# A change to a kernel

A Trainium2 kernel in Tile. Each change is traced through the code before it is run; then its result is given, and at the end why.

## The inputs

From the reference program:

~~~python
D_MODEL = 1024
BATCH = 1
SEQ = 256
DEPTH = 1
DEC_BATCH = 1
DEC_SEQ = 256
PAST_LEN = 128
N_META = 16
SSM_HEADS = 16
SSM_HEAD_DIM = 64
D_SSM = SSM_HEADS * SSM_HEAD_DIM
SSM_GROUPS = 2
HEADS_PER_GROUP = SSM_HEADS // SSM_GROUPS
D_STATE = 128
D_CONV = 5
D_CONV_CH = D_SSM + 2 * SSM_GROUPS * D_STATE
CHUNK = 128
META_PAD = CHUNK - N_META
MLA_HEADS = 8
QK_NOPE_DIM = 64
QK_ROPE_DIM = 32
V_HEAD_DIM = 64
Q_LORA_RANK = 384
KV_LORA_RANK = 256
D_ATTN = MLA_HEADS * V_HEAD_DIM
ROPE_THETA = 10000.0
Q_BLOCK = 128
D_MIX = D_SSM + D_ATTN
SPLIT_Z = D_SSM
SPLIT_XBC = SPLIT_Z + D_CONV_CH
SPLIT_DT = SPLIT_XBC + 2 * SSM_HEADS
SPLIT_CQ = SPLIT_DT + Q_LORA_RANK
SPLIT_CKV = SPLIT_CQ + KV_LORA_RANK
D_IN_PROJ = SPLIT_CKV + QK_ROPE_DIM
PEER_HEADS = 8
N_KEYS = 128
N_EXPERTS = N_KEYS * N_KEYS
PEER_TOPK = 16
D_KEY = 256
D_SUBKEY = D_KEY // 2
PEER_BLOCK = 256
DEEPNORM_ALPHA = (2.0 * DEPTH) ** 0.25
DEEPNORM_BETA = (8.0 * DEPTH) ** -0.25
EPS = 1e-5
~~~

The reference program's inputs, by name, type and shape:

~~~text
x_prompt: float32 [1, 256, 1024]
x_sample: float32 [1, 256, 1024]
meta_tokens: float32 [16, 1024]
ln_in_g: float32 [1024]
ln_in_b: float32 [1024]
w_in: float32 [1, 1024, 3264]
conv_w: float32 [1, 5, 1536]
conv_b: float32 [1, 1536]
dt_bias_fwd: float32 [1, 16]
dt_bias_bwd: float32 [1, 16]
a_log_fwd: float32 [1, 16]
a_log_bwd: float32 [1, 16]
d_skip: float32 [1, 16]
ssm_norm_g: float32 [1, 1024]
q_norm_g: float32 [1, 384]
w_uq: float32 [1, 384, 768]
kv_norm_g: float32 [1, 256]
w_ukv: float32 [1, 256, 1024]
attn_norm_g: float32 [1, 512]
w_out: float32 [1, 1536, 1024]
ln1_g: float32 [1, 1024]
ln1_b: float32 [1, 1024]
peer_w_query: float32 [1, 1024, 2048]
peer_sub_keys: float32 [1, 2, 8, 128, 128]
peer_u: float32 [1, 16384, 1024]
peer_v: float32 [1, 16384, 1024]
ln2_g: float32 [1, 1024]
ln2_b: float32 [1, 1024]
~~~

## The kernel

This version passes the check below. Parts that the changes do not touch are left out, as marked.

~~~python
import math
from contextlib import ExitStack
import concourse.bass as bass
import concourse.tile as tile
from concourse import mybir
F32 = mybir.dt.float32
F32R = mybir.dt.float32r
I32 = mybir.dt.int32
F16 = mybir.dt.float16
U32 = mybir.dt.uint32
AF = mybir.ActivationFunctionType
OP = mybir.AluOpType
AX = mybir.AxisListType
PSUM = bass.MemoryType.PSUM
D = 1024
NM = 16
L = 272
T = 256
HS = 16
HA = 8
KEYS = 128
TOPK = 16
EPS = 1e-5
ALPHA = 2.0 ** 0.25
NCAND = 80
BIG = -3.0e38
GT = 0
ND = 384
GSC = 2.0 ** 14
LAG = 24
TC = {"schedule_with_timeline_sim": True}
GRATE = 2.1
GSTART = 1000
NAT = 3
HP = 400
G_ACT = (1,)
G_POOL = (0,)
TILES = ((0, 16), (16, 128), (144, 128))
def build(ctx, tc, i, o):
    nc = tc.nc
    const = ctx.enter_context(tc.tile_pool(name="const", bufs=1))
    small = ctx.enter_context(tc.tile_pool(name="small", bufs=2))
    dram = ctx.enter_context(tc.tile_pool(name="dram", bufs=1, space=bass.MemoryType.DRAM))
    wst = ctx.enter_context(tc.tile_pool(name="wst", bufs=2))
    blk = ctx.enter_context(tc.tile_pool(name="blk", bufs=1))
    def pool(name, bufs, side="left", space=None):
        kw = {"space": space} if space is not None else {"side": side}
        return tc.tile_pool(name=name, bufs=bufs, reuse_waits="tile", **kw)
    def bcast_row(ap, n):
        return bass.AP(tensor=ap.tensor, offset=ap.offset, ap=[[0, 128], [1, n]])
    def cload(name, shape, src):
        t = const.tile(shape, F32, name=name)
        nc.scalar.dma_start(t, src)
        return t
    ln = ExitStack()
    s1 = ExitStack()
    ph = s1.enter_context(pool("ph", 1, "right"))
    phw = s1.enter_context(pool("phw", 3, "right"))
    pha = ln.enter_context(pool("pha", 1))
    lnp = ln.enter_context(pool("lnp", 2))
    lning = lnp.tile([128, D], F32, name="lning", bufs=1)
    nc.scalar.dma_start(lning, bcast_row(i["ln_in_g"], D))
    lninb = lnp.tile([128, D], F32, name="lninb", bufs=1)
    nc.scalar.dma_start(lninb, bcast_row(i["ln_in_b"], D))
    mats = cload("mats", [128, 3, 128], i["mats"])
    ident, TI, TE = mats[:, 0], mats[:, 1], mats[:, 2]
    chans = cload("chans", [128, 89], i["chans"])
    chalf = chans[:, :72]
    nc.vector.tensor_scalar(chalf, chalf, 0.5, None, op0=OP.mult)
    convp = chalf.rearrange("p (u c) -> p u c", u=12)
    gq, gkv, gssm, gattn = chans[:, 72:75], chans[:, 75:77], chans[:, 77:85], chans[:, 85:89]
    rope = cload("rope", [128, L], i["rope"])
    dtb = cload("dtb", [128, 32], bcast_row(i["dt_bias"], 32))
    aneg = cload("aneg", [128, 32], bcast_row(i["a_log"], 32))
    dskip = cload("dskip", [128, HS], bcast_row(i["d_skip"], HS))
    notTI = const.tile([128, 128], F32, name="notTI")
    notTE = const.tile([128, 128], F32, name="notTE")
    nc.gpsimd.tensor_scalar(notTI, TI, -1.0, 1.0, op0=OP.mult, op1=OP.add)
    nc.gpsimd.tensor_scalar(notTE, TE, -1.0, 1.0, op0=OP.mult, op1=OP.add)
    ones = const.tile([128, 128], F32, name="ones")
    nc.vector.memset(ones, 1.0)
    eps = const.tile([128, 1], F32, name="eps")
    nc.vector.memset(eps, EPS)
    hd = [dram.tile([128, D], F32, name=f"hd{t}") for t in range(4)]
    zd = [dram.tile([128, D], F32, name=f"zd{t}") for t in range(4)]
    x1d = [dram.tile([128, D], F32, name=f"x1d{t}") for t in range(4)]
    gd = dram.tile([ND // 16, 128, 2048], F32, name="gd")
    def stream(src, n, lo_eng, own=None):
        p, x, nb, W = (own, "a", 1, 512) if own else (wst, "w", 2, 1024)
        raw = p.tile([128, W], F32, name=x + "raw", bufs=2)
        nc.sync.dma_start(raw[:, :n], src)
        hi = p.tile([128, W], F32R, name=x + "hi", bufs=nb)
        lo = p.tile([128, W], F32R, name=x + "lo", bufs=nb)
        nc.scalar.copy(hi[:, :n], raw[:, :n])
        lo_eng.tensor_tensor(lo[:, :n], raw[:, :n], hi[:, :n], op=OP.subtract)
        return hi[:, :n], lo[:, :n]
    def mm3(out, parts, n_done=0, n_all=None):
        n_all = n_all or 3 * len(parts)
        n = n_done
        for ah, al, bh, bl in parts:
            for a, b in ((ah, bh), (ah, bl), (al, bh)):
                nc.tensor.matmul(out, a, b, start=(n == 0), stop=(n == n_all - 1))
                n += 1
    def rstd_of(out, ms, P, scale):
        w = small.tile([128, 3], F32, name="nr")
        v, t, y = w[:P, 0:1], w[:P, 1:2], w[:P, 2:3]
        nc.vector.tensor_scalar(v, ms, scale, EPS, op0=OP.mult, op1=OP.add)
        nc.vector.tensor_single_scalar(t.bitcast(I32), v.bitcast(I32), 1, op=OP.logical_shift_right)
        nc.vector.tensor_scalar(y.bitcast(I32), t.bitcast(I32), -1.0, float(0x5F3759DF), op0=OP.mult, op1=OP.add)
        for it in range(3):
            nc.vector.scalar_tensor_tensor(t, y, v, y, op0=OP.mult, op1=OP.mult)
            nc.vector.tensor_scalar(t, t, -0.5, 1.5, op0=OP.mult, op1=OP.add)
            nc.vector.tensor_tensor(out if it == 2 else y, y, t, op=OP.mult)
    def layer_norm(dst, x, P, g, b):
        st = small.tile([128, 2, 6], F32, name="ln_st")
        mv = small.tile([128, 2], F32, name="ln_mv")
        rs = small.tile([128, 1], F32, name="ln_rs")
        for c in range(2):
            nc.vector.bn_stats(st[:P, c], x[:P, c * 512:(c + 1) * 512])
        nc.vector.bn_aggr(mv[:P], st[:P])
        rstd_of(rs[:P], mv[:P, 1:2], P, 1.0)
        nc.vector.tensor_scalar(dst[:P], x[:P], mv[:P, 0:1], rs[:P], op0=OP.subtract, op1=OP.mult)
        nc.vector.tensor_tensor(dst[:P], dst[:P], g[:P], op=OP.mult)
        nc.gpsimd.tensor_tensor(dst[:P], dst[:P], b[:P], op=OP.add)
    def transpose_split(pt, src, P, k0, dsts):
        for j in range(4):
            nc.tensor.transpose(pt[:, j, :P], src[:P, (k0 + j) * 128:(k0 + j + 1) * 128], ident[:P, :P])
        for hi, lo in dsts:
            nc.scalar.copy(hi, pt[:, :, :P])
            nc.vector.tensor_tensor(lo, pt[:, :, :P], hi, op=OP.subtract)
    def transpose_gain(pt, src, k0, dst, g):
        for j in range(4):
            nc.tensor.transpose(pt[:, j], src[:, (k0 + j) * 128:(k0 + j + 1) * 128], ident)
        nc.vector.tensor_tensor(dst, pt, g.to_broadcast([128, 4, 128]), op=OP.mult)
    def blk_tile(shape):
        return blk.tile(shape, F32, name="blk", bufs=4)
    xbc = [blk_tile([128, 12, L]) for _ in range(2)]
    yn = [blk_tile([128, 12, T]) for _ in range(2)]
    misc = [const.tile([128, L], F32, name=f"misc{s}") for s in range(2)]
    s2 = ExitStack()
    pp = s2.enter_context(pool("pp", 1, space=PSUM))
    def pm():
        return pp.tile([128, 512], F32, name="mm", bufs=3)
    def at():
        return pp.tile([128, 512], F32, name="at", bufs=NAT)
    def sa():
        return pp.tile([128, 512], F32, name="sa", bufs=5 - NAT)
    def quad(p):
        return p.rearrange("p (a b) -> p a b", a=4)
    hT = [(q.tile([128, 8, L], F32R, name=f"hTh{s}"), q.tile([128, 8, L], F32R, name=f"hTl{s}"))
          for s, q in ((0, pha), (1, ph))]
    cqkv = {}
    def ln_in(ts):
        for t in ts:
            P = NM if t < 0 else 128
            x = lnp.tile([128, D], F32, name="xin")
            nc.sync.dma_start(x[:P], i["meta"] if t < 0 else i[f"x{t // 2}"][(t % 2) * 128:(t % 2 + 1) * 128])
            h = lnp.tile([128, D], F32, name="hln")
            layer_norm(h, x, P, lning, lninb)
            if t >= 0:
                nc.sync.dma_start(hd[t], h)
            for k0 in (0, 4):
                if t < 0:
                    d = [(hT[s][0][:, k0:k0 + 4, :NM], hT[s][1][:, k0:k0 + 4, :NM]) for s in range(2)]
                else:
                    c0 = NM + (t % 2) * 128
                    d = [(hT[t // 2][0][:, k0:k0 + 4, c0:c0 + 128], hT[t // 2][1][:, k0:k0 + 4, c0:c0 + 128])]
                transpose_split(quad(at()), h, P, k0, d)
            yield 1
    md = s1.enter_context(pool("md", 1, "right"))
    mw = s1.enter_context(pool("mw", 2, "right"))
    def A_LO():
        return nc.vector
    def mla(s):
        C = cqkv[s]
        cn_hi = md.tile([128, 5, L], F32R, name="cn_hi")
        cn_lo = md.tile([128, 5, L], F32R, name="cn_lo")
        rs = []
        for a, b in ((0, 3), (3, 5)):
            pst = pm()
            for k in range(a, b):
                sq = mw.tile([128, L], F32, name="sq", bufs=3)
                nc.scalar.activation(sq, C[:, k], AF.Square)
                nc.tensor.matmul(pst[:, :L], ones, sq, start=(k == a), stop=(k == b - 1))
            r = mw.tile([128, L], F32, name="sq", bufs=3)
            nc.scalar.activation(r, pst[:, :L], AF.Sqrt, bias=eps, scale=1.0 / (128 * (b - a)))
            rs.append(r)
        for a, b, g, r in ((0, 3, gq, rs[0]), (3, 5, gkv, rs[1])):
            nc.vector.reciprocal(r, r)
            for k in range(a, b):
                nc.vector.scalar_tensor_tensor(C[:, k], C[:, k], g[:, k - a:k - a + 1], r, op0=OP.mult, op1=OP.mult)
            nc.scalar.copy(cn_hi[:, a:b], C[:, a:b])
            nc.gpsimd.tensor_tensor(cn_lo[:, a:b], C[:, a:b], cn_hi[:, a:b], op=OP.subtract)
        yield 1
        kT = md.tile([96, HA, L], F32, name="kT")
        V = md.tile([96, 3, 512], F32, name="V")
        kr = mw.tile([32, 3, L], F32, name="qr", bufs=1)
        nc.vector.tensor_tensor(kr[:, 0], misc[s][64:96], rope[64:96], op=OP.mult)
        nc.vector.tensor_tensor(kr[:, 1], misc[s][96:128], rope[96:128], op=OP.mult)
        nc.vector.tensor_tensor(kr[:, 2], kr[:, 0], kr[:, 1], op=OP.add)
        nc.vector.tensor_copy(kT[64:96], kr[:, 2, None, :].to_broadcast([32, HA, L]))
        for h in range(HA):
            if h % 2 == 0:
                khi, klo = stream(i["w_uk"][h // 2], 512, A_LO(), mw)
                khi = khi.rearrange("p (h k m) -> p h k m", h=2, k=2)
                klo = klo.rearrange("p (h k m) -> p h k m", h=2, k=2)
            pk = pm()
            mm3(pk[:, :L], [(khi[:, h % 2, k], klo[:, h % 2, k], cn_hi[:, 3 + k], cn_lo[:, 3 + k]) for k in range(2)])
            nc.scalar.copy(kT[0:64, h], pk[0:64, :L])
            if h == 3:
                yield 1
        for n in range(2):
            vhi, vlo = stream(i["w_uv"][n], 512, A_LO(), mw)
            vhi = vhi.rearrange("p (k m) -> p k m", k=2)
            vlo = vlo.rearrange("p (k m) -> p k m", k=2)
            for j, (c0, P) in enumerate(((0, 96), (96, 96), (192, 80))):
                pv = pm()[:, :256]
                mm3(pv[:P], [(cn_hi[:, 3 + k, c0:c0 + P], cn_lo[:, 3 + k, c0:c0 + P], vhi[:, k], vlo[:, k])
                             for k in range(2)])
                nc.scalar.copy(V[:P, j, n * 256:(n + 1) * 256], pv[:P])
        yield 1
        ob = [mw.tile([128, 512], F32, name="ob") for _ in range(2)]
        sc = 1.0 / math.sqrt(96.0)
        for h in range(HA):
            qhi, qlo = stream(i["w_uq"][h], 384, A_LO(), mw)
            qhi = qhi.rearrange("p (k m) -> p k m", k=3)
            qlo = qlo.rearrange("p (k m) -> p k m", k=3)
            pq = pm()
            mm3(pq[:, :T], [(qhi[:, k], qlo[:, k], cn_hi[:, k, NM:], cn_lo[:, k, NM:]) for k in range(3)])
            qT = mw.tile([96, T], F32, name="qT")
            nc.scalar.copy(qT[0:64], pq[0:64, :T])
            qr = mw.tile([32, 3, L], F32, name="qr", bufs=1)[:, :2, :T]
            nc.vector.tensor_tensor(qr[:, 0], pq[64:96, :T], rope[64:96, NM:], op=OP.mult)
            nc.vector.tensor_tensor(qr[:, 1], pq[96:128, :T], rope[96:128, NM:], op=OP.mult)
            nc.vector.tensor_tensor(qT[64:96], qr[:, 0], qr[:, 1], op=OP.add)
            for t in range(2):
                ps = at()
                nc.tensor.matmul(ps[:, :L], qT[:, t * 128:(t + 1) * 128], kT[:, h], start=True, stop=True)
                mx = small.tile([128, 2], F32, name="mx")
                nc.vector.tensor_reduce(mx[:, 0:1], ps[:, :L], axis=AX.X, op=OP.max)
                nc.vector.tensor_scalar(mx[:, 0:1], mx[:, 0:1], -sc, None, op0=OP.mult)
                Pm = mw.tile([128, 288], F32, name="Pm")
# ... lines 243 to 247 left out
                PT = mw.tile([96, 3, 128], F32, name="PT")
                nc.vector.tensor_copy(PT, p2[:96, :384].rearrange("p (a b) -> p a b", a=3))
                rv = small.tile([128, 1], F32, name="rv")
# ... lines 251 to 256 left out
        for t in range(2):
            jk = mw.tile([128, 512], F16, name="sq", bufs=3)
            r = small.tile([128, 1], F32, name="mlr")
# ... lines 260 to 264 left out
    def win(s):
        H, Lo = hT[s]
        for u in (12, 13, 14, 15, 16, 17, 8, 9, 10, 11, 0, 1, 2, 3, 4, 5, 6, 7):
            hi, lo = stream(i["w_in"][u], 1024, nc.gpsimd)
            hi = hi.rearrange("p (k m) -> p k m", k=8)
            lo = lo.rearrange("p (k m) -> p k m", k=8)
            pt = pm()[:, :L]
            mm3(pt, [(hi[:, k], lo[:, k], H[:, k], Lo[:, k]) for k in range(8)])
            if u < 12:
                cv = phw.tile([128, L], F32, name="cv")
                w = convp[:, u]
                nc.scalar.activation(cv, pt, AF.Identity, bias=w[:, 5:6], scale=w[:, 2:3])
                for j in (0, 1, 3, 4):
                    a, b = max(0, 2 - j), L - max(0, j - 2)
                    nc.vector.scalar_tensor_tensor(cv[:, a:b], pt[:, a + j - 2:b + j - 2], w[:, j:j + 1],
                                                   cv[:, a:b], op0=OP.mult, op1=OP.add)
                th = phw.tile([128, L], F32, name="th", bufs=2)
                nc.scalar.activation(th, cv, AF.Tanh)
                nc.vector.scalar_tensor_tensor(xbc[s][:, u], th, 1.0, cv, op0=OP.add, op1=OP.mult)
            elif u == 12:
                nc.scalar.copy(misc[s], pt)
            else:
                if u == 13:
                    cqkv[s] = ph.tile([128, 5, L], F32, name="cqkv")
                nc.scalar.copy(cqkv[s][:, u - 13], pt)
            yield 1
        for c in range(4):
            w = []
            for kh in range(2):
                hi, lo = stream(i["w_z"][2 * c + kh], 1024, nc.gpsimd)
                w.append((hi.rearrange("p (k m) -> p k m", k=4), lo.rearrange("p (k m) -> p k m", k=4)))
            for t in range(2):
                sl = slice(NM + t * 128, NM + (t + 1) * 128)
                pz = pm()[:, :256]
                mm3(pz, [(H[:, k, sl], Lo[:, k, sl], w[k // 4][0][:, k % 4], w[k // 4][1][:, k % 4])
                         for k in range(8)])
                th = phw.tile([128, L], F32, name="th", bufs=2)[:, :256]
                nc.scalar.activation(th, pz, AF.Tanh, scale=0.5)
                zt = phw.tile([128, L], F32, name="cv")[:, :256]
                nc.vector.scalar_tensor_tensor(zt, th, 1.0, pz, op0=OP.add, op1=OP.mult)
                nc.sync.dma_start(zd[2 * s + t][:, c * 256:(c + 1) * 256], zt)
                yield 1
    def step(gen, n=1):
        for _ in range(n):
            if next(gen, None) is None:
                return False
        return True
    def mix(main, *others):
        acc = [0.0] * len(others)
        n = 0
        for _ in main:
            for q, (g, rate) in enumerate(others):
                acc[q] += rate
                while acc[q] >= 1.0:
                    acc[q] -= 1.0
                    step(g)
    sst = ExitStack()
    ss_p = []
    def ssd(s):
        sd, sw = ss_p
        X = xbc[s]
        dt = sd.tile([128, 3, 32], F32, name="dt")
        dA = sd.tile([128, 3, 32], F32, name="dA")
        nc.gpsimd.memset(dt, 0.0)
        pt = sa()
        for j, (c0, P) in enumerate(TILES):
            nc.tensor.transpose(pt[:P, j * 32:(j + 1) * 32], misc[s][0:32, c0:c0 + P], ident[:32, :32])
            nc.vector.tensor_tensor(dt[:P, j], pt[:P, j * 32:(j + 1) * 32], dtb[:P], op=OP.add)
        e = sw.tile([128, 512], F32, name="xs_s")[:, :384].rearrange("p (a b) -> p a b", a=4)
# ... lines 334 to 353 left out
        rows = sw.tile([128, 512], F32, name="A2", bufs=1)[:HS]
        nc.scalar.copy(rows, pr[:HS])
        rd = dram.tile([HS, 512], F32, name=f"rd{s}")
# ... lines 357 to 362 left out
        cs = sd.tile([128, 8, 32], F32, name="cs")
        ex = sd.tile([128, 8, 32], F32, name="ex")
# ... lines 365 to 370 left out
        ex0 = sd.tile([NM, 2, 32], F32, name="ex0")
        nc.scalar.activation(ex0, pc0[:NM, :64].rearrange("p (a b) -> p a b", a=2), AF.Exp)
        xw = sd.tile([128, 4, HS], F32, name="xw")
# ... lines 374 to 377 left out
        yg = [sd.tile([128, D], F32, name=f"y{j}") for j in range(2)]
        ss = small.tile([128, 2, 2], F32, name="ss")
        for g in range(2):
            Bt, Ct = X[:, 8 + g], X[:, 10 + g]
            raw, mf, mb = [], {}, {}
            for j, (c0, P) in enumerate(TILES):
                pb = sa()
                nc.tensor.matmul(pb[:P, :256], Bt[:, c0:c0 + P], Ct[:, NM:], start=True, stop=True)
                r = sw.tile([128, 256], F32, name=f"cb{j}", bufs=1)
                nc.scalar.copy(r[:P], pb[:P, :256])
                raw.append(r)
                if j:
                    dcol = slice((j - 1) * 128, j * 128)
                    mf[j] = sw.tile([128, 128], F32, name=f"mf{j}", bufs=1)
                    mb[j] = sw.tile([128, 128], F32, name=f"mb{j}", bufs=1)
# ... lines 393 to 395 left out
            for j, (c0, P) in enumerate(TILES):
# ... lines 397 to 399 left out
                xx = sw.tile([128, 512], F32, name=f"xt{j}", bufs=1)
# ... lines 401 to 403 left out
            def scaled(j, w):
                P = TILES[j][1]
                t = sw.tile([128, 512], F32, name="xs_s")
                nc.gpsimd.tensor_tensor(t[:P].rearrange("p (h d) -> p h d", h=8),
                                        xt[j][:P].rearrange("p (h d) -> p h d", h=8),
                                        w[:P, hs, None].to_broadcast([P, 8, 64]), op=OP.mult)
                return t
            for j in (1, 2):
                dcol = slice((j - 1) * 128, j * 128)
                pd = sa()
                for q in range(2):
                    R = sw.tile([128, 4, 2, 128], F32, name="R", bufs=1)
# ... lines 416 to 418 left out
                    A = sw.tile([128, 4, 128], F32, name="A")
                    A2 = quad(sw.tile([128, 512], F32, name="A2", bufs=1))
                    Dm = sw.tile([128, 4, 128], F32, name="Dm")
# ... lines 422 to 445 left out
                t2 = sw.tile([128, 512], F32, name="t2")
# ... lines 447 to 453 left out
                if j == 1:
# ... lines 455 to 457 left out
                    t3 = sw.tile([128, 512], F32, name="t2")
# ... lines 459 to 463 left out
                zt = sw.tile([128, 512], F32, name="t2")
                nc.sync.dma_start(zt, zd[2 * s + j - 1][:, g * 512:(g + 1) * 512])
                nc.vector.scalar_tensor_tensor(y, y, 0.5, zt, op0=OP.mult, op1=OP.mult)
                jk = sw.tile([128, 512], F16, name="jk", bufs=1)
                nc.scalar.activation(jk, y, AF.Square, accum_out=ss[:, j - 1, g:g + 1])
                yield 1
        for j in range(2):
            r = small.tile([128, 1], F32, name="ssr")
# ... lines 472 to 474 left out
            for k0 in (0, 4):
                transpose_gain(quad(sa()), yg[j], k0,
                               yn[s][:, k0:k0 + 4, j * 128:(j + 1) * 128], gssm[:, k0:k0 + 4, None])
        yield 1
    lq = {}
    def wout(s):
        lp = lq["lp"]
        h = [lp.tile([128, D], F32, name="hres", bufs=2) for _ in range(2)]
        for t in range(2):
            nc.sync.dma_start(h[t], hd[2 * s + t])
        for c in range(2):
            cl = slice(c * 512, (c + 1) * 512)
            acc = [pm() for t in range(2)]
            for n, k in enumerate((8, 9, 10, 11, 0, 1, 2, 3, 4, 5, 6, 7)):
                if n % 2 == 0:
                    hi, lo = stream(i["w_out"][c, (k // 2)], 1024, nc.gpsimd if n % 4 else nc.vector)
                yh = lp.tile([128, T], F32R, name="yh", bufs=2)
                yl = lp.tile([128, T], F32R, name="yl", bufs=2)
                nc.scalar.copy(yh, yn[s][:, k])
                nc.vector.tensor_tensor(yl, yn[s][:, k], yh, op=OP.subtract)
                kl = slice((k % 2) * 512, (k % 2 + 1) * 512)
                for t in range(2):
                    tl = slice(t * 128, (t + 1) * 128)
                    mm3(acc[t], [(yh[:, tl], yl[:, tl], hi[:, kl], lo[:, kl])], n_done=3 * n, n_all=36)
                yield 1
            with tc.high_priority(offset=HP):
                for t in range(2):
                    nc.vector.scalar_tensor_tensor(h[t][:, cl], h[t][:, cl], ALPHA, acc[t], op0=OP.mult, op1=OP.add)
        for t in range(2):
            with tc.high_priority(offset=HP):
                layer_norm(h[t], h[t], 128, lq["g"], lq["b"])
                nc.sync.dma_start(x1d[2 * s + t], h[t])
                c0 = (2 * s + t) * 128
                for k0 in (0, 4):
                    transpose_split(quad(at()), h[t], 128, k0,
                                    [(x1T_hi[:, k0:k0 + 4, c0:c0 + 128], x1T_lo[:, k0:k0 + 4, c0:c0 + 128])])
            yield 1
    def queries(s):
        for hh in range(16):
            key = rt2.tile([128, 128], F32, name="key")
            nc.sync.dma_start(key, i["keysT"][:, hh])
            hi, lo = stream(i["w_q"][hh], 1024, nc.gpsimd)
            hi = hi.rearrange("p (k m) -> p k m", k=8)
            lo = lo.rearrange("p (k m) -> p k m", k=8)
            pq = pm()[:, :T]
            sl = slice(s * T, (s + 1) * T)
            mm3(pq, [(hi[:, k], lo[:, k], x1T_hi[:, k, sl], x1T_lo[:, k, sl]) for k in range(8)])
            qs = rt2.tile([128, T], F32, name="qs")
            nc.scalar.copy(qs, pq)
            psc = quad(at())
            for t in range(2):
                nc.tensor.matmul(psc[:, t], qs[:, t * 128:(t + 1) * 128], key, start=True, stop=True)
            for t in range(2):
                S = psc[:, t]
                v, ix = tv[2 * s + t][:, hh], ti[2 * s + t][:, hh]
                nc.vector.max(v[:, 0:8], S)
                nc.vector.max_index(ix[:, 0:8], v[:, 0:8], S)
                S2 = rt2.tile([128, 128], F32, name="S2")
                nc.vector.match_replace(S2, v[:, 0:8], S, BIG)
                nc.vector.max(v[:, 8:16], S2)
                nc.vector.max_index(ix[:, 8:16], v[:, 8:16], S2)
            yield 1
    slots, bank = {}, {"f": at}
    def route(t):
        V = nc.vector
        v = tv[t].rearrange("p (h a) k -> p h a k", a=2)
        cand = rp.tile([128, 8, NCAND], F32, name="cand")
        c0 = 0
        for a0, na, nb in ((0, 1, 16), (1, 1, 16), (2, 2, 8), (4, 4, 4), (8, 8, 2)):
            V.tensor_tensor(cand[:, :, c0:c0 + 16].rearrange("p h (a b) -> p h a b", a=na),
                            v[:, :, 0, a0:a0 + na, None].to_broadcast([128, 8, na, nb]),
                            v[:, :, 1, None, 0:nb].to_broadcast([128, 8, na, nb]), op=OP.add)
            c0 += 16
        tops = rp.tile([128, 8, 16], F32, name="tops")
        topp = rp.tile([128, 8, 16], U32, name="topp")
        for h in range(8):
            V.max(tops[:, h, 0:8], cand[:, h])
            V.max_index(topp[:, h, 0:8], tops[:, h, 0:8], cand[:, h])
            c2 = rp2.tile([128, NCAND], F32, name="c2")
# ... lines 554 to 561 left out
        sm = small.tile([128, 8], F32, name="sm")
        V.tensor_reduce(sm, sh, axis=AX.X, op=OP.add)
        V.reciprocal(sm, sm)
        ij = rp.tile([128, 3, 128], F32, name="ij")
# ... lines 566 to 570 left out
        w = rp.tile([128, 4, 8, 16], U32, name="dec")
        q2 = cand.rearrange("p h c -> p (h c)")[:, :128].rearrange("p (h k) -> p h k", h=8).bitcast(U32)
        ab = rp.tile([128, 2, 8, 16], F16, name="ab")
# ... lines 574 to 587 left out
        for half in range(2):
            ex = rp.tile([128, 8, 16, 16], F16, name="lx")
            eq = rp.tile([128, 8, 16, 16], F16, name="lq")
# ... lines 591 to 604 left out
        ijT = rp.tile([128, 4, 128], F16, name="ijT", bufs=2)
        nc.vector.tensor_copy(ijT[:, 0:3], pT[:, 0:3])
        nc.vector.tensor_tensor(ijT[:, 3], pT[:, 2], ijT[:, 2], op=OP.subtract)
        gl32 = rp.tile([128, 128], F32, name="gl32", bufs=2)
        nc.vector.tensor_copy(gl32, ijT[:, 3])
        slots[t] = ijT, gl32
        yield 1
    def gbuild(t):
        ijT, gl32 = slots[t]
        for b in range(8):
            stg = stgp.tile([128, 128, 16], F32, name="stg", bufs=2)
            for hb in range(2):
                c = b * 16 + hb * 8
                ohb = gb.tile([128, 128, 8], F16, name="ohb")
                oha = gb.tile([128, 128, 8], F16, name="oha")
                ohg = gb.tile([128, 128, 8], F16, name="ohg")
                it, jt, g0, g1 = (ijT[:, x, None, c:c + 8].to_broadcast([128, 128, 8]) for x in range(4))
                nc.vector.tensor_tensor(ohb, iota8, jt, op=OP.is_equal)
                nc.vector.tensor_tensor(oha, iota8, it, op=OP.is_equal)
                nc.vector.tensor_tensor(ohg, oha, g0, op=OP.mult)
                if hb in G_ACT:
                    for e in range(8):
                        nc.scalar.activation(oha[:, :, e], oha[:, :, e], AF.Copy, scale=gl32[:, c + e:c + e + 1])
                else:
                    (nc.gpsimd if hb in G_POOL else nc.vector).tensor_tensor(oha, oha, g1, op=OP.mult)
                for q4 in range(2):
                    pg = quad(bank["f"]())
                    for q in range(4):
                        e = q4 * 4 + q
                        nc.tensor.matmul(pg[:, q], ohb[:, :, e], ohg[:, :, e], start=True, stop=False)
                        nc.tensor.matmul(pg[:, q], ohb[:, :, e], oha[:, :, e], start=False, stop=True)
                    e0 = hb * 8 + q4 * 4
                    nc.scalar.activation(stg[:, :, e0:e0 + 4], pg.rearrange("p q i -> p i q"), AF.Copy,
                                         scale=1.0 / GSC)
                yield 1
            nc.scalar.dma_start(gd[(t - 1) * 8 + b], stg.rearrange("p i t -> p (i t)"))
    for _ in ln_in((-1, 0, 1)):
        pass
    lnb = ln_in((2, 3))
    w0, a0 = win(0), None
    for n in range(6):
        step(w0)
        if n >= 4:
            step(lnb)
    mix(w0, (mla0 := mla(0), 1.05))
    step(mla0, 100)
    step(lnb, 10)
    ln.close()
    ss_p.extend((sst.enter_context(pool("sd", 1)), sst.enter_context(pool("sw", 2))))
    nc.scalar.activation(aneg, aneg, AF.Exp)
    nc.vector.tensor_scalar(aneg, aneg, -1.0, None, op0=OP.mult)
    w1, sd0 = win(1), ssd(0)
    for n in range(6):
        step(w1)
        step(sd0)
    mix(w1, (mla1 := mla(1), 1.05), (sd0, 0.6))
    step(sd0, 100)
    step(mla1, 100)
    s1.close()
    xt_pool = ctx.enter_context(pool("x1Tp", 1, "right"))
    x1T_hi = xt_pool.tile([128, 8, 512], F32R, name="x1T_hi")
    x1T_lo = xt_pool.tile([128, 8, 512], F32R, name="x1T_lo")
    rt = ExitStack()
    rt1 = rt.enter_context(pool("rt1", 1, "right"))
    rt2 = rt.enter_context(pool("rt2", 2, "right"))
    tv = [rt1.tile([128, 16, 16], F32, name=f"tv{t}") for t in range(4)]
    ti = [rt1.tile([128, 16, 16], U32, name=f"ti{t}") for t in range(4)]
    lp = lq["lp"] = s2.enter_context(pool("lp", 1, "right"))
    for n, v in (("g", "ln1_g"), ("b", "ln1_b")):
        lq[n] = lp.tile([128, D], F32, name=v)
        nc.scalar.dma_start(lq[n], bcast_row(i[v], D))
    sd1 = ssd(1)
    mix(wout(0), (sd1, 0.25))
    mix(queries(0), (sd1, 0.5))
    step(sd1, 100)
    sst.close()
    gp = ctx.enter_context(pool("gp", 1))
    stgp = ctx.enter_context(pool("stgp", 1))
    rp = rt.enter_context(pool("rp", 1))
    rp2 = rt.enter_context(pool("rp2", 2))
    eidx = gp.tile([128, 128], I32, name="eidx")
    ggate = gp.tile([128, 128], F32, name="ggate")
    iotaA = rp.tile([128, 16, 16], F16, name="iotaA")
    nc.gpsimd.iota(iotaA, pattern=[[1, 16], [0, 16]], base=0, channel_multiplier=0, allow_small_or_imprecise_dtypes=True)
    r0 = route(0)
    mix(wout(1), (r0, 0.5))
    step(r0, 100)
    x1g = gp.tile([128, D], F32, name="x1g")
    nc.sync.dma_start(x1g, x1d[GT])
    act = gp.tile([128, 128], F32, name="act")
    def gather(tab, n):
        r = gp.tile([128, D], F32, name="row", bufs=3)
        nc.gpsimd.indirect_dma_start(out=r, out_offset=None, in_=tab,
                                     in_offset=bass.IndirectOffsetOnAxis(ap=eidx[:, n:n + 1], axis=0))
        return r
    def gathered():
        for n in range(128):
            r = gather(i["u"], n)
            nc.vector.scalar_tensor_tensor(r, r, 1.0, x1g, op0=OP.mult, op1=OP.mult, accum_out=act[:, n:n + 1])
            yield 1
        nc.scalar.activation(act, act, AF.Gelu)
        nc.vector.tensor_tensor(act, act, ggate, op=OP.mult)
        nc.vector.tensor_scalar(x1g, x1g, ALPHA, None, op0=OP.mult)
        for n in range(128):
            r = gather(i["v"], n)
            nc.vector.scalar_tensor_tensor(x1g, r, act[:, n:n + 1], x1g, op0=OP.mult, op1=OP.add)
            yield 1
    gg = gathered()
    r1 = route(1)
    mix(queries(1), (r1, 1.0))
    s2.close()
    p3 = ctx.enter_context(pool("p3", 1, space=PSUM))
    gb = rt.enter_context(pool("gb", 2))
    iota8 = gb.tile([128, 128, 8], F16, name="iota8", bufs=1)
    nc.gpsimd.iota(iota8, pattern=[[1, 128], [0, 8]], base=0, channel_multiplier=0, allow_small_or_imprecise_dtypes=True)
    def gbank():
        return p3.tile([128, 512], F32, name="pv", bufs=6)
    bank["f"] = gbank
    hblk, gblk, dw = {}, {}, []
    def up(c):
        hi, lo = stream(i["uT"][c], 1024, nc.gpsimd)
        hi = hi.rearrange("p (k m) -> p k m", k=8)
        lo = lo.rearrange("p (k m) -> p k m", k=8)
        pu = p3.tile([128, 512], F32, name="pu", bufs=2)[:, :ND]
        mm3(pu, [(hi[:, k], lo[:, k], x1T_hi[:, k, 128:], x1T_lo[:, k, 128:]) for k in range(8)])
        if c % 8 == 0:
            hblk[c // 8] = blk_tile([128, 8, ND])
        nc.scalar.activation(hblk[c // 8][:, c % 8], pu, AF.Gelu)
    acc = []
    def down(c):
        if c % 8 == 0:
            g = stgp.tile([128, ND // 16, 8, 16], F32, name="stg", bufs=2)
            nc.sync.dma_start(g.rearrange("p b i t -> p b (i t)"),
                              bass.AP(tensor=gd.tensor, offset=gd.offset + c * 16,
                                      ap=[[2048, 128], [128 * 2048, ND // 16], [1, 128]]))
            gblk[c // 8] = g
        hi, lo = stream(i["v"][c * 128:(c + 1) * 128], 1024, nc.vector)
        w = dw[0].tile([128, ND], F32, name="w")
        wh = dw[0].tile([128, ND], F32R, name="wh")
        wl = dw[0].tile([128, ND], F32R, name="wl")
        nc.vector.tensor_tensor(w.rearrange("p (b t) -> p b t", t=16),
                                hblk[c // 8][:, c % 8].rearrange("p (b t) -> p b t", t=16),
                                gblk[c // 8][:, :, c % 8], op=OP.mult)
        nc.scalar.copy(wh, w)
        nc.vector.tensor_tensor(wl, w, wh, op=OP.subtract)
        if c == 0:
            acc.extend(gbank() for _ in range(6))
        for t in range(3):
            tl = slice(t * 128, (t + 1) * 128)
            for q in range(2):
                ql = slice(q * 512, (q + 1) * 512)
                mm3(acc[2 * t + q], [(wh[:, tl], wl[:, tl], hi[:, ql], lo[:, ql])], n_done=3 * c, n_all=384)
    def chain():
        for f, t in ((gbuild, 1), (route, 2), (gbuild, 2), (route, 3), (gbuild, 3)):
            for _ in f(t):
                yield 1
    n, cu, gacc = 0, 0, 0.0
    for _ in chain():
        n += 1
        if n % 2 == 0 and cu < LAG:
            up(cu)
            cu += 1
        if n > GSTART:
            step(gg, 1)
    rt.close()
    dw.append(ctx.enter_context(pool("dw", 2, "right")))
    for c in range(LAG, 128 + LAG):
        while cu < 128 and cu <= c:
            up(cu)
            cu += 1
        down(c - LAG)
        gacc += GRATE
        while gacc >= 1.0:
            gacc -= 1.0
            step(gg)
    step(gg, 1000)
    with pool("fin", 2) as fin:
        ln2g = fin.tile([128, D], F32, name="ln2g", bufs=1)
        nc.scalar.dma_start(ln2g, bcast_row(i["ln2_g"], D))
        ln2b = fin.tile([128, D], F32, name="ln2b", bufs=1)
        nc.scalar.dma_start(ln2b, bcast_row(i["ln2_b"], D))
        for t in range(4):
            if t == GT:
                h = x1g
            else:
                h = fin.tile([128, D], F32, name="h2")
                nc.sync.dma_start(h, x1d[t])
                for c in range(2):
                    cl = slice(c * 512, (c + 1) * 512)
                    nc.vector.scalar_tensor_tensor(h[:, cl], h[:, cl], ALPHA, acc[2 * (t - 1) + c], op0=OP.mult, op1=OP.add)
            layer_norm(h, h, 128, ln2g, ln2b)
            nc.sync.dma_start(o[f"y{t // 2}"][(t % 2) * 128:(t % 2 + 1) * 128], h)
def layout(inp):
    import numpy as np
    a = {k: np.asarray(v) for k, v in inp.items()}
    f = np.ascontiguousarray
    r = {}
    r["x0"], r["x1"], r["meta"] = a["x_prompt"][0], a["x_sample"][0], a["meta_tokens"]
    for n in ("ln_in_g", "ln_in_b"):
        r[n] = a[n]
    for n in ("ln1_g", "ln1_b", "ln2_g", "ln2_b", "d_skip"):
        r[n] = a[n][0]
    r["dt_bias"] = np.concatenate([a["dt_bias_fwd"][0], a["dt_bias_bwd"][0]])
    r["a_log"] = np.concatenate([a["a_log_fwd"][0], a["a_log_bwd"][0]])
    w = a["w_in"][0]
    z, xb, dt, cq, ckv, kr = (w[:, s:e] for s, e in
                              ((0, 1024), (1024, 2560), (2560, 2592), (2592, 2976), (2976, 3232), (3232, 3264)))
    krs = np.concatenate([kr[:, 16:], kr[:, :16]], 1)
    chan = np.concatenate([xb, dt, dt, kr, krs, cq, ckv], 1)
    r["w_in"] = chan.reshape(8, 128, 18, 128).transpose(2, 1, 0, 3).reshape(18, 128, 1024)
    r["w_z"] = z.reshape(2, 4, 128, 4, 256).transpose(3, 0, 2, 1, 4).reshape(8, 128, 1024)
    cw = np.concatenate([a["conv_w"][0], a["conv_b"]], 0).reshape(6, 12, 128).transpose(2, 1, 0).reshape(128, 72)
    r["chans"] = f(np.concatenate([cw] + [a[n][0].reshape(-1, 128).T for n in
                                          ("q_norm_g", "kv_norm_g", "ssm_norm_g", "attn_norm_g")], 1))
    uq = a["w_uq"][0].reshape(384, 8, 96)
    uq = np.concatenate([uq, uq[:, :, 80:96], uq[:, :, 64:80]], 2)
    r["w_uq"] = f(uq.reshape(3, 128, 8, 128).transpose(2, 1, 0, 3).reshape(8, 128, 384))
    ukv = a["w_ukv"][0].reshape(2, 128, 8, 128)
    r["w_uk"] = f(ukv.reshape(2, 128, 4, 2, 128).transpose(2, 1, 3, 0, 4).reshape(4, 128, 512))
    r["w_uv"] = f(ukv[..., 64:].reshape(2, 128, 2, 256).transpose(2, 1, 0, 3).reshape(2, 128, 512))
    r["w_out"] = f(a["w_out"][0].reshape(6, 2, 128, 2, 512).transpose(3, 0, 2, 1, 4).reshape(2, 6, 128, 1024))
    r["w_q"] = f(a["peer_w_query"][0].reshape(8, 128, 16, 128).transpose(2, 1, 0, 3).reshape(16, 128, 1024))
    r["keysT"] = f(a["peer_sub_keys"][0].transpose(3, 1, 0, 2).reshape(128, 16, 128))
    r["u"], r["v"] = a["peer_u"][0], a["peer_v"][0]
    r["uT"] = r["u"].reshape(128, 128, 8, 128).transpose(0, 3, 2, 1).reshape(128, 128, 1024)
    u = np.arange(128)
    r["mats"] = f(np.stack([np.eye(128), u[:, None] <= u[None], u[:, None] < u[None]], 1).astype(np.float32))
    inv = np.float32(10000.0) ** (-np.arange(16, dtype=np.float32) / np.float32(16))
    ang = np.arange(L, dtype=np.float32)[:, None] * inv[None]
    c, s = np.cos(ang).T, np.sin(ang).T
    r["rope"] = f(np.concatenate([np.zeros((64, L), np.float32), c, c, -s, s], 0).astype(np.float32))
    return {k: f(v) for k, v in r.items()}
def kernel(**inputs):
# ... lines 838 to 842 left out
    ins = {k: nc.dram_tensor(f"in_{k}", v.shape, mybir.dt.from_np(v.dtype), kind="ExternalInput").ap()
           for k, v in arrays.items()}
    outs = {f"y{s}": nc.dram_tensor(f"out_y{s}", (T, D), F32, kind="ExternalOutput").ap() for s in range(2)}
# ... lines 846 to 851 left out
~~~

## The check

Each version is built for the chip and then run in the instruction-level simulator with its race detector on. The run must end, and the outputs must be finite and agree with the reference within bounds. A version can fail by a data race, a semaphore race, a deadlock, NaN or inf, wrong values, a read of memory that it has not written, or a refusal by the build. The simulator fills memory that was never written with NaN and refuses most reads of bytes that still belong to an earlier tile. Tile gives a tile its slot at its first write; tiles of one tag take their slots in the order in which the code first writes them, while other ready work may be reordered; a deadlock over slots is found when the kernel is built. The race detector takes semaphore waits and drains, with what follows from them, as order. Queue order serves between TensorE's matmuls and transposes, except in the row-tile case below; on another engine it does not order a compute instruction's write after an earlier compute instruction's read, whatever the distance. It also counts as data races, when nothing orders them, two engines on one PSUM bank and 32-partition quadrant, reads included; two matmuls from different row tiles of one tiling mode into one bank and quadrant; and two Pool instructions in which different Q7 cores both read or both write the same 16 partitions, the cores being counted from each operand's start partition. A wait on an engine's compute instruction covers its earlier compute instructions. Most reads of SBUF or PSUM bytes last written under another tensor's name are refused, padding included.

## Change 1, to the kernel above

~~~diff
--- before.py
+++ after.py
@@ -1,3 +1,4 @@
+import itertools
 import math
 from contextlib import ExitStack
 import concourse.bass as bass
@@ -24,14 +25,15 @@
 ALPHA = 2.0 ** 0.25
 NCAND = 80
 BIG = -3.0e38
-GT = 0
+GT = 3
 ND = 384
 GSC = 2.0 ** 14
-LAG = 24
+LAG = 32
+RAWS = 4
+NL = 4
+CRATE = (1.0, 1.4)
 TC = {"schedule_with_timeline_sim": True}
-GRATE = 2.1
-GSTART = 1000
-NAT = 3
+GRATE = 2.3
 HP = 400
 G_ACT = (1,)
 G_POOL = (0,)
@@ -69,7 +71,8 @@
     nc.vector.tensor_scalar(chalf, chalf, 0.5, None, op0=OP.mult)
     convp = chalf.rearrange("p (u c) -> p u c", u=12)
     gq, gkv, gssm, gattn = chans[:, 72:75], chans[:, 75:77], chans[:, 77:85], chans[:, 85:89]
-    rope = cload("rope", [128, L], i["rope"])
+    rope = ph.tile([128, L], F32, name="rope")
+    nc.scalar.dma_start(rope, i["rope"])
     dtb = cload("dtb", [128, 32], bcast_row(i["dt_bias"], 32))
     aneg = cload("aneg", [128, 32], bcast_row(i["a_log"], 32))
     dskip = cload("dskip", [128, HS], bcast_row(i["d_skip"], HS))
@@ -86,8 +89,8 @@
     x1d = [dram.tile([128, D], F32, name=f"x1d{t}") for t in range(4)]
     gd = dram.tile([ND // 16, 128, 2048], F32, name="gd")
     def stream(src, n, lo_eng, own=None):
-        p, x, nb, W = (own, "a", 1, 512) if own else (wst, "w", 2, 1024)
-        raw = p.tile([128, W], F32, name=x + "raw", bufs=2)
+        p, x, nr, nb, W = own or (wst, "w", 2, 2, 1024)
+        raw = p.tile([128, W], F32, name=x + "raw", bufs=nr)
         nc.sync.dma_start(raw[:, :n], src)
         hi = p.tile([128, W], F32R, name=x + "hi", bufs=nb)
         lo = p.tile([128, W], F32R, name=x + "lo", bufs=nb)
@@ -119,9 +122,10 @@
             nc.vector.bn_stats(st[:P, c], x[:P, c * 512:(c + 1) * 512])
         nc.vector.bn_aggr(mv[:P], st[:P])
         rstd_of(rs[:P], mv[:P, 1:2], P, 1.0)
-        nc.vector.tensor_scalar(dst[:P], x[:P], mv[:P, 0:1], rs[:P], op0=OP.subtract, op1=OP.mult)
-        nc.vector.tensor_tensor(dst[:P], dst[:P], g[:P], op=OP.mult)
-        nc.gpsimd.tensor_tensor(dst[:P], dst[:P], b[:P], op=OP.add)
+        for c in range(2):
+            cl = slice(c * 512, (c + 1) * 512)
+            nc.vector.scalar_tensor_tensor(dst[:P, cl], x[:P, cl], mv[:P, 0:1], g[:P, cl], op0=OP.subtract, op1=OP.mult)
+            nc.vector.scalar_tensor_tensor(dst[:P, cl], dst[:P, cl], rs[:P], b[:P, cl], op0=OP.mult, op1=OP.add)
     def transpose_split(pt, src, P, k0, dsts):
         for j in range(4):
             nc.tensor.transpose(pt[:, j, :P], src[:P, (k0 + j) * 128:(k0 + j + 1) * 128], ident[:P, :P])
@@ -136,15 +140,12 @@
         return blk.tile(shape, F32, name="blk", bufs=4)
     xbc = [blk_tile([128, 12, L]) for _ in range(2)]
     yn = [blk_tile([128, 12, T]) for _ in range(2)]
-    misc = [const.tile([128, L], F32, name=f"misc{s}") for s in range(2)]
-    s2 = ExitStack()
-    pp = s2.enter_context(pool("pp", 1, space=PSUM))
-    def pm():
-        return pp.tile([128, 512], F32, name="mm", bufs=3)
-    def at():
-        return pp.tile([128, 512], F32, name="at", bufs=NAT)
-    def sa():
-        return pp.tile([128, 512], F32, name="sa", bufs=5 - NAT)
+    misc = [const.tile([128, L], F32, name="misc0")]
+    pp = ctx.enter_context(pool("pp", 1, space=PSUM))
+    def banks(*ns):
+        it = itertools.cycle(ns)
+        return lambda: pp.tile([128, 512], F32, name=f"bank{next(it)}")
+    pm, at, sa, pu_bank = banks(0, 1, 2), banks(3, 4, 5), banks(6, 7), banks(0, 1)
     def quad(p):
         return p.rearrange("p (a b) -> p a b", a=4)
     hT = [(q.tile([128, 8, L], F32R, name=f"hTh{s}"), q.tile([128, 8, L], F32R, name=f"hTl{s}"))
@@ -201,7 +202,7 @@
         nc.vector.tensor_copy(kT[64:96], kr[:, 2, None, :].to_broadcast([32, HA, L]))
         for h in range(HA):
             if h % 2 == 0:
-                khi, klo = stream(i["w_uk"][h // 2], 512, A_LO(), mw)
+                khi, klo = stream(i["w_uk"][h // 2], 512, A_LO(), (mw, "a", 2, 1, 512))
                 khi = khi.rearrange("p (h k m) -> p h k m", h=2, k=2)
                 klo = klo.rearrange("p (h k m) -> p h k m", h=2, k=2)
             pk = pm()
@@ -210,7 +211,7 @@
             if h == 3:
                 yield 1
         for n in range(2):
-            vhi, vlo = stream(i["w_uv"][n], 512, A_LO(), mw)
+            vhi, vlo = stream(i["w_uv"][n], 512, A_LO(), (mw, "a", 2, 1, 512))
             vhi = vhi.rearrange("p (k m) -> p k m", k=2)
             vlo = vlo.rearrange("p (k m) -> p k m", k=2)
             for j, (c0, P) in enumerate(((0, 96), (96, 96), (192, 80))):
@@ -222,7 +223,7 @@
         ob = [mw.tile([128, 512], F32, name="ob") for _ in range(2)]
         sc = 1.0 / math.sqrt(96.0)
         for h in range(HA):
-            qhi, qlo = stream(i["w_uq"][h], 384, A_LO(), mw)
+            qhi, qlo = stream(i["w_uq"][h], 384, A_LO(), (mw, "a", 2, 1, 512))
             qhi = qhi.rearrange("p (k m) -> p k m", k=3)
             qlo = qlo.rearrange("p (k m) -> p k m", k=3)
             pq = pm()
@@ -487,7 +488,7 @@
             acc = [pm() for t in range(2)]
             for n, k in enumerate((8, 9, 10, 11, 0, 1, 2, 3, 4, 5, 6, 7)):
                 if n % 2 == 0:
-                    hi, lo = stream(i["w_out"][c, (k // 2)], 1024, nc.gpsimd if n % 4 else nc.vector)
+                    hi, lo = stream(i["w_out"][c, (k // 2)], 1024, nc.gpsimd if n % 4 or s else nc.vector)
                 yh = lp.tile([128, T], F32R, name="yh", bufs=2)
                 yl = lp.tile([128, T], F32R, name="yl", bufs=2)
                 nc.scalar.copy(yh, yn[s][:, k])
@@ -534,7 +535,7 @@
                 nc.vector.max(v[:, 8:16], S2)
                 nc.vector.max_index(ix[:, 8:16], v[:, 8:16], S2)
             yield 1
-    slots, bank = {}, {"f": at}
+    slots, bank = {}, {"f": sa}
     def route(t):
         V = nc.vector
         v = tv[t].rearrange("p (h a) k -> p h a k", a=2)
@@ -637,7 +638,7 @@
                     nc.scalar.activation(stg[:, :, e0:e0 + 4], pg.rearrange("p q i -> p i q"), AF.Copy,
                                          scale=1.0 / GSC)
                 yield 1
-            nc.scalar.dma_start(gd[(t - 1) * 8 + b], stg.rearrange("p i t -> p (i t)"))
+            nc.scalar.dma_start(gd[t * 8 + b], stg.rearrange("p i t -> p (i t)"))
     for _ in ln_in((-1, 0, 1)):
         pass
     lnb = ln_in((2, 3))
@@ -651,6 +652,7 @@
     step(lnb, 10)
     ln.close()
     ss_p.extend((sst.enter_context(pool("sd", 1)), sst.enter_context(pool("sw", 2))))
+    misc.append(ss_p[0].tile([128, L], F32, name="misc1"))
     nc.scalar.activation(aneg, aneg, AF.Exp)
     nc.vector.tensor_scalar(aneg, aneg, -1.0, None, op0=OP.mult)
     w1, sd0 = win(1), ssd(0)
@@ -669,7 +671,7 @@
     rt2 = rt.enter_context(pool("rt2", 2, "right"))
     tv = [rt1.tile([128, 16, 16], F32, name=f"tv{t}") for t in range(4)]
     ti = [rt1.tile([128, 16, 16], U32, name=f"ti{t}") for t in range(4)]
-    lp = lq["lp"] = s2.enter_context(pool("lp", 1, "right"))
+    lp = lq["lp"] = rt.enter_context(pool("lp", 1, "right"))
     for n, v in (("g", "ln1_g"), ("b", "ln1_b")):
         lq[n] = lp.tile([128, D], F32, name=v)
         nc.scalar.dma_start(lq[n], bcast_row(i[v], D))
@@ -686,14 +688,21 @@
     ggate = gp.tile([128, 128], F32, name="ggate")
     iotaA = rp.tile([128, 16, 16], F16, name="iotaA")
     nc.gpsimd.iota(iotaA, pattern=[[1, 16], [0, 16]], base=0, channel_multiplier=0, allow_small_or_imprecise_dtypes=True)
-    r0 = route(0)
-    mix(wout(1), (r0, 0.5))
-    step(r0, 100)
+    gb = rt.enter_context(pool("gb", 2))
+    iota8 = gb.tile([128, 128, 8], F16, name="iota8", bufs=1)
+    nc.gpsimd.iota(iota8, pattern=[[1, 128], [0, 8]], base=0, channel_multiplier=0, allow_small_or_imprecise_dtypes=True)
+    def chain(*parts):
+        for f, t in parts:
+            for _ in f(t):
+                yield 1
+    ch = chain((route, 0), (gbuild, 0), (route, 1), (gbuild, 1))
+    mix(wout(1), (ch, CRATE[0]))
+    mix(queries(1), (ch, CRATE[1]))
     x1g = gp.tile([128, D], F32, name="x1g")
     nc.sync.dma_start(x1g, x1d[GT])
     act = gp.tile([128, 128], F32, name="act")
     def gather(tab, n):
-        r = gp.tile([128, D], F32, name="row", bufs=3)
+        r = dw[0].tile([128, D], F32, name="vraw", bufs=RAWS)
         nc.gpsimd.indirect_dma_start(out=r, out_offset=None, in_=tab,
                                      in_offset=bass.IndirectOffsetOnAxis(ap=eidx[:, n:n + 1], axis=0))
         return r
@@ -710,23 +719,14 @@
             nc.vector.scalar_tensor_tensor(x1g, r, act[:, n:n + 1], x1g, op0=OP.mult, op1=OP.add)
             yield 1
     gg = gathered()
-    r1 = route(1)
-    mix(queries(1), (r1, 1.0))
-    s2.close()
-    p3 = ctx.enter_context(pool("p3", 1, space=PSUM))
-    gb = rt.enter_context(pool("gb", 2))
-    iota8 = gb.tile([128, 128, 8], F16, name="iota8", bufs=1)
-    nc.gpsimd.iota(iota8, pattern=[[1, 128], [0, 8]], base=0, channel_multiplier=0, allow_small_or_imprecise_dtypes=True)
-    def gbank():
-        return p3.tile([128, 512], F32, name="pv", bufs=6)
-    bank["f"] = gbank
+    bank["f"] = banks(2, 3, 4, 5, 6, 7)
     hblk, gblk, dw = {}, {}, []
     def up(c):
         hi, lo = stream(i["uT"][c], 1024, nc.gpsimd)
         hi = hi.rearrange("p (k m) -> p k m", k=8)
         lo = lo.rearrange("p (k m) -> p k m", k=8)
-        pu = p3.tile([128, 512], F32, name="pu", bufs=2)[:, :ND]
-        mm3(pu, [(hi[:, k], lo[:, k], x1T_hi[:, k, 128:], x1T_lo[:, k, 128:]) for k in range(8)])
+        pu = pu_bank()[:, :ND]
+        mm3(pu, [(hi[:, k], lo[:, k], x1T_hi[:, k, :ND], x1T_lo[:, k, :ND]) for k in range(8)])
         if c % 8 == 0:
             hblk[c // 8] = blk_tile([128, 8, ND])
         nc.scalar.activation(hblk[c // 8][:, c % 8], pu, AF.Gelu)
@@ -738,62 +738,62 @@
                               bass.AP(tensor=gd.tensor, offset=gd.offset + c * 16,
                                       ap=[[2048, 128], [128 * 2048, ND // 16], [1, 128]]))
             gblk[c // 8] = g
-        hi, lo = stream(i["v"][c * 128:(c + 1) * 128], 1024, nc.vector)
+        hi, lo = stream(i["v"][c * 128:(c + 1) * 128], 1024, nc.vector, (dw[0], "v", RAWS, NL, 1024))
         w = dw[0].tile([128, ND], F32, name="w")
-        wh = dw[0].tile([128, ND], F32R, name="wh")
-        wl = dw[0].tile([128, ND], F32R, name="wl")
+        wh = dw[0].tile([128, ND], F32R, name="wh", bufs=NL)
+        wl = dw[0].tile([128, ND], F32R, name="wl", bufs=NL)
         nc.vector.tensor_tensor(w.rearrange("p (b t) -> p b t", t=16),
                                 hblk[c // 8][:, c % 8].rearrange("p (b t) -> p b t", t=16),
                                 gblk[c // 8][:, :, c % 8], op=OP.mult)
         nc.scalar.copy(wh, w)
         nc.vector.tensor_tensor(wl, w, wh, op=OP.subtract)
         if c == 0:
-            acc.extend(gbank() for _ in range(6))
-        for t in range(3):
-            tl = slice(t * 128, (t + 1) * 128)
-            for q in range(2):
-                ql = slice(q * 512, (q + 1) * 512)
-                mm3(acc[2 * t + q], [(wh[:, tl], wl[:, tl], hi[:, ql], lo[:, ql])], n_done=3 * c, n_all=384)
-    def chain():
-        for f, t in ((gbuild, 1), (route, 2), (gbuild, 2), (route, 3), (gbuild, 3)):
-            for _ in f(t):
-                yield 1
+            acc.extend(banks(n)() for n in range(2, 8))
+        return wh, wl, hi, lo
+    def outer(c, t, wh, wl, hi, lo):
+        tl = slice(t * 128, (t + 1) * 128)
+        for q in range(2):
+            ql = slice(q * 512, (q + 1) * 512)
+            mm3(acc[2 * t + q], [(wh[:, tl], wl[:, tl], hi[:, ql], lo[:, ql])], n_done=3 * c, n_all=384)
     n, cu, gacc = 0, 0, 0.0
-    for _ in chain():
+    for _ in itertools.chain(ch, chain((route, 2), (gbuild, 2), (route, 3))):
         n += 1
         if n % 2 == 0 and cu < LAG:
             up(cu)
             cu += 1
-        if n > GSTART:
-            step(gg, 1)
     rt.close()
     dw.append(ctx.enter_context(pool("dw", 2, "right")))
-    for c in range(LAG, 128 + LAG):
-        while cu < 128 and cu <= c:
+    for c in range(128 - NL):
+        while cu < min(128, 8 * (c // 8 + 3) + c % 8 + 1):
             up(cu)
             cu += 1
-        down(c - LAG)
+        ops = down(c)
+        for t in range(3):
+            outer(c, t, *ops)
         gacc += GRATE
         while gacc >= 1.0:
             gacc -= 1.0
             step(gg)
     step(gg, 1000)
-    with pool("fin", 2) as fin:
-        ln2g = fin.tile([128, D], F32, name="ln2g", bufs=1)
-        nc.scalar.dma_start(ln2g, bcast_row(i["ln2_g"], D))
-        ln2b = fin.tile([128, D], F32, name="ln2b", bufs=1)
-        nc.scalar.dma_start(ln2b, bcast_row(i["ln2_b"], D))
-        for t in range(4):
-            if t == GT:
-                h = x1g
-            else:
-                h = fin.tile([128, D], F32, name="h2")
-                nc.sync.dma_start(h, x1d[t])
-                for c in range(2):
-                    cl = slice(c * 512, (c + 1) * 512)
-                    nc.vector.scalar_tensor_tensor(h[:, cl], h[:, cl], ALPHA, acc[2 * (t - 1) + c], op0=OP.mult, op1=OP.add)
-            layer_norm(h, h, 128, ln2g, ln2b)
-            nc.sync.dma_start(o[f"y{t // 2}"][(t % 2) * 128:(t % 2 + 1) * 128], h)
+    xs = blk_tile([128, 3, D])
+    gb2 = blk_tile([128, 2, D])
+    for t in range(3):
+        nc.sync.dma_start(xs[:, t], x1d[t])
+    for n, v in enumerate(("ln2_g", "ln2_b")):
+        nc.scalar.dma_start(gb2[:, n], bcast_row(i[v], D))
+    def finish(t, h):
+        if t != GT:
+            for c in range(2):
+                cl = slice(c * 512, (c + 1) * 512)
+                nc.vector.scalar_tensor_tensor(h[:, cl], h[:, cl], ALPHA, acc[2 * t + c], op0=OP.mult, op1=OP.add)
+        layer_norm(h, h, 128, gb2[:, 0], gb2[:, 1])
+        nc.sync.dma_start(o[f"y{t // 2}"][(t % 2) * 128:(t % 2 + 1) * 128], h)
+    last = [(c, *down(c)) for c in range(128 - NL, 128)]
+    finish(GT, x1g)
+    for t in range(3):
+        for ops in last:
+            outer(ops[0], t, *ops[1:])
+        finish(t, xs[:, t])
 def layout(inp):
     import numpy as np
     a = {k: np.asarray(v) for k, v in inp.items()}
~~~

### Trace

1. The hunks in order.
- Constants: GT 0→3, LAG 24→32, new RAWS=4, NL=4, CRATE; GSTART and NAT go.
- `rope` moves from `const` to `ph`.
- `stream` takes `own` as a 5-tuple (pool, prefix, raw bufs, hi/lo bufs, width).
- `layer_norm`: two fused Vector instructions per 512 columns, no Pool add.
- `misc1` moves to `sd`. PSUM tags become bank0..bank7, in a pool on `ctx`.
- `mla` passes the tuple. `wout` picks Pool for lo when `n % 4 or s`.
- `bank["f"]` starts as `sa`; gd index `t * 8 + b`.
- `lp` moves to `rt`; `gb` and `iota8` open earlier; chain over tiles 0 and 1 runs beside `wout(1)` and `queries(1)`.
- Gather rows use `dw[0]` tag `vraw`; `up` reads x1T columns 0..383.
- `down` returns operands, `outer` does the matmuls; the last four c are held back; `finish` uses `blk` tiles instead of pool `fin`.

2. `rope`: `ph` is entered before the load. Readers are in `mla` only, and `step(mla1, 100)` precedes `s1.close()`. The name is written whole by `nc.scalar.dma_start(rope, i["rope"])`. Closed.

3. `misc1`: `misc.append(...)` comes before `w1` is stepped, and u == 12 is the first unit, so `nc.scalar.copy(misc[s], pt)` writes all 272 columns before `mla(1)` or `ssd(1)` reads. `sst.close()` follows `step(sd1, 100)`. `win(0)` and `ssd(0)` index misc[0], still in const.

4. `layer_norm`: first (x − mean)·g, then ·rs + b, which equals the old formula. In place (dst is x) each half is elementwise at the same offset. All operands start at partition 0, so the Vector quadrant rule on two SBUF inputs is not touched. `gb2[:, 0]` is [128, 1024] and `g[:P, cl]` is [128, 512]. Mean and rs are fp32 [P, 1]. Legal.

5. `stream`: `p, x, nr, nb, W = own or (wst, "w", 2, 2, 1024)`. For mla it gives araw 2, ahi 1, alo 1, width 512, as before.

6. PSUM banks: eight tags of one 2 KiB bank, 16 KiB in all, which fills PSUM exactly. pm cycles 0,1,2; at 3,4,5; sa 6,7, the same 3+3+2 as before. Can a fixed cycle block? In `wout` with c=0 acc takes two pm banks, with c=1 the third and the first again; that one waits for the `scalar_tensor_tensor` of c=0, which needs only finished matmuls. While `ch` runs it uses banks 6,7, and `sd1` has ended. No cycle.

7. Later phase: `bank["f"] = banks(2,...,7)` and `pu_bank` 0,1. `gbuild` looks up `bank["f"]()` at each call, so a suspended generator changes over cleanly. acc takes banks 2..7 at down(0), after the chain is exhausted; afterwards only `pu_bank` makes tiles. `start` holds only for n=0, i.e. c=0, once per bank, each accumulator alone in its bank, so no group's `first_mm` clears another's bits, the rule of the Trainium skill's PSUM page.

8. Chain order. `wout(1)` yields 26 times, `queries(1)` 16: 26 + about 22 steps of `ch`. route(0) and route(1) read tv[0], tv[1], written by `queries(0)`. Routes 2 and 3 come after `queries(1)`. An early end of `ch` is harmless, since `step` returns False. Part of `route` is left out; its branch on GT is not printed. The printed use needs eidx and ggate written by route(GT): route(3) runs before the first `step(gg)`, which is now only in the main loop.

9. Indices. gd rows: t=0..2, b=0..7 give 0..23, and ND // 16 = 24. Block order is tokens 0..383. `up` reads `x1T_hi[:, k, :ND]`, the same tokens, and `outer` slices t=0..2 into acc[2t+q]. `finish` adds acc[2 * t + c] to x1d[t], and tile 3 goes through x1g = x1d[3]. The load of x1g follows `wout(1)`, which writes x1d[3]. Consistent.

10. `blk` slots, four. hblk[0..3] follow xbc and yn; the chain makes at most 32 ups. Main loop: c=0 limit 25; c=7 limit 32; c=8 limit 33, so up(32) needs a fifth hblk, after down(7), the last reader of hblk[0]. c=103 limit 128, so hblk[12..15] are live. After c=123, xs takes hblk[12]'s slot and gb2 hblk[13]'s; both are dead after c=111. hblk[15] survives for c=124..127. Sizes 12288 and 8192 against 13056. No deadlock.

11. Held-back operands: `last` makes four sets of wh, wl, vhi, vlo; each tag has NL=4, and sets 120..123 have been consumed by `outer` in code before. `w` is transient. gblk[15] is loaded at c=120. Then per t, c runs 124..127, n reaches 383 and stop is set before `finish(t)`. The Vector read of banks 2,3 beside matmuls on 4..7 is on other banks.

12. `vraw` is shared by gathers (Pool) and v loads (SP), four slots, all [128, 1024] F32. Each has readers issued right behind it: copy and subtract for the load, one stt for the gather. Does a gather block the lo subtracts of `up` on Pool for ever? The slot's holder is drained by Vector and Scalar, and those wait on no later Pool work: `down` uses `nc.vector`. Gathers total 256; 2.3·124 ≈ 285 covers them, so `step(gg, 1000)` has nothing left. `finish(GT, x1g)` is after.

13. Space, final phase, bytes: const 4896, small 704, wst 24576, blk 52224 make 82400; x1T 32768; gp 5632; stgp 24576; dw 3·16384 + 3072 + 2·6144 = 64512. Sum 209888 against about 208 KiB.

14. Space, `wout(1)` with `ch`: 82400 + x1T 32768 + rt1 8192 + rt2 4096 + lp 20480 + gp 5632 + stgp 24576 = 178144. Printed rp: iotaA 512, cand 2560, tops and topp 1024, ij 1536, dec 2048, ab 512, lx and lq 8192, ijT 2048, gl32 1024 = 19456. rp2 640, gb 12288 + 2048. Sum 212576, which is a few hundred bytes under about 208 KiB. `sh` comes from left-out lines; a tile of its own of 512 bytes would cross that figure. The Trainium skill gives the usable size only as about 208 KiB, so this cannot be decided here; moving `rope` and `misc1` out removes 2176 bytes from just this phase.

15. Closing order: `rt` closes gb, rp2, rp on the left, then lp, rt2, rt1 on the right; gp, stgp, xt_pool stay. Stack order holds, and `dw` opens after it.

16. Weighing. The only open place is the total of step 14, where the printed tiles fit by a few hundred bytes. No certain fault was met elsewhere. The riskiest new access is hblk reuse beside the blk-held finish tiles, closed by `8 * (c // 8 + 3) + c % 8 + 1`. The forecast is that the version passes, with a build refusal for space as the alternative.

Verdict before the run: it passes the check (chance of passing: 77 in 100).

### Result

The version passed the check.

## Why change 1 passed

A near version read memory that it had not written, or went out of bounds:

~~~text
RuntimeError: Attempt to read data for sbuf tensor tv2_4270 (id: 673) accessed memory that's potentially conflicting with
  - kT_2600 (line 196, 
~~~

From that version to this one (the hunks that bear on the fault; 15 others are left out):

~~~diff
--- before.py
+++ after.py
@@ -692,20 +692,16 @@
     iota8 = gb.tile([128, 128, 8], F16, name="iota8", bufs=1)
     nc.gpsimd.iota(iota8, pattern=[[1, 128], [0, 8]], base=0, channel_multiplier=0, allow_small_or_imprecise_dtypes=True)
-    def chain():
-        for t in range(3):
-            for f in (route, gbuild):
-                for _ in f(t):
-                    yield 1
-        for _ in route(3):
-            yield 1
-    ch = chain()
+    def chain(*parts):
+        for f, t in parts:
+            for _ in f(t):
+                yield 1
+    ch = chain((route, 0), (gbuild, 0), (route, 1), (gbuild, 1))
     mix(wout(1), (ch, CRATE[0]))
     mix(queries(1), (ch, CRATE[1]))
-    s2.close()
     x1g = gp.tile([128, D], F32, name="x1g")
     nc.sync.dma_start(x1g, x1d[GT])
     act = gp.tile([128, 128], F32, name="act")
     def gather(tab, n):
-        r = dw[0].tile([128, D], F32, name="row", bufs=4)
+        r = dw[0].tile([128, D], F32, name="vraw", bufs=RAWS)
         nc.gpsimd.indirect_dma_start(out=r, out_offset=None, in_=tab,
                                      in_offset=bass.IndirectOffsetOnAxis(ap=eidx[:, n:n + 1], axis=0))
@@ -756,12 +749,13 @@
         nc.vector.tensor_tensor(wl, w, wh, op=OP.subtract)
         if c == 0:
-            acc.extend(gbank() for _ in range(6))
-        for t in range(3):
-            tl = slice(t * 128, (t + 1) * 128)
-            for q in range(2):
-                ql = slice(q * 512, (q + 1) * 512)
-                mm3(acc[2 * t + q], [(wh[:, tl], wl[:, tl], hi[:, ql], lo[:, ql])], n_done=3 * c, n_all=384)
+            acc.extend(banks(n)() for n in range(2, 8))
+        return wh, wl, hi, lo
+    def outer(c, t, wh, wl, hi, lo):
+        tl = slice(t * 128, (t + 1) * 128)
+        for q in range(2):
+            ql = slice(q * 512, (q + 1) * 512)
+            mm3(acc[2 * t + q], [(wh[:, tl], wl[:, tl], hi[:, ql], lo[:, ql])], n_done=3 * c, n_all=384)
     n, cu, gacc = 0, 0, 0.0
-    for _ in ch:
+    for _ in itertools.chain(ch, chain((route, 2), (gbuild, 2), (route, 3))):
         n += 1
         if n % 2 == 0 and cu < LAG:
~~~

The easiest place to break was a router pass running before its scores exist. `route(t)` reads all of `tv[t]`, and `queries(1)` fills `tv[2]` and `tv[3]` one `hh` per yield. Here `ch` holds only tiles 0 and 1, which `queries(0)` has filled. `itertools.chain(ch, chain((route, 2), (gbuild, 2), (route, 3)))` starts route 2 only after `mix(queries(1), (ch, CRATE[1]))` has ended.

The near version put `for t in range(3)` of route and gbuild, then route 3, into the chain driven inside those mixes. `wout(1)` yields 26 times and `queries(1)` 16 times, so at the passing version's rates of 1.0 and 1.4 there are 26 + 22 = 48 steps available. By the printed yields tiles 0 and 1 take 17 each, so step 35 begins route 2. That comes after the seventh yield of `queries(1)`, with `tv[2]` filled only for `hh` 0 to 6. The count may shift with left-out lines of `route` and with the near version's `CRATE`, whose values are not printed.

The remaining heads' bytes still carried the earlier `kT` of the closed `md` pool, on the same right side. The message names exactly that: a read of `tv2` conflicting with `kT`. The reading instruction is likely the `cand` sum.

Deciding rule, from the stated check and the message: most reads of bytes that still belong to an earlier tile are refused, this read of `tv2` among them. Tile cannot order a read after a write that the code emits later.

On a chip. No chip run of this version is shown, and a pass in the simulator leaves that open.

The trace in hindsight. The forecast was right. Step 8 decided it, with "Routes 2 and 3 come after `queries(1)`"; it did not count how far a longer chain would run into `queries(1)`. The recount gives 26 and 22 steps, 209888 and 212576 bytes, the `up` limits 25, 32, 33 and 128, and `n` ending at 383. Step 14 left open whether a left-out `sh` tile crosses the limit; the build took the kernel, so space sufficed. Steps 8 and 14 rested partly on left-out lines of `route`. Step 16 ranked the `hblk` reuse as riskiest; the near run shows the chain order was another live risk.

To carry over. When a consumer generator is interleaved with the generator that produces its input, count the yields and rates to find at which producer step each consumer part starts. Confirm that every slice it reads has been emitted by then.
